# A change to a kernel

A Trainium2 kernel in Tile for eight cores. Each change is traced through the code before it is run; then its result is given, and at the end why.

## The inputs

From the reference program:

~~~python
D_MODEL = 1024
BATCH = 1
SEQ = 512
DEPTH = 1
CHUNK = 64
N_HEADS = 8
HEAD_DIM = 64
D_ATTN = N_HEADS * HEAD_DIM
LEFT_CHUNKS = 8
BAND = (LEFT_CHUNKS + 1) * CHUNK
REL_CLIP = 128
N_REL = 2 * REL_CLIP + 1
D_CONV = D_MODEL // 2
CONV_W = 31
N_BRANCH = 2
D_IN = 2 * D_CONV + 3 * D_ATTN + N_BRANCH * D_MODEL
PEER_HEADS = 8
PEER_NKEYS = 128
PEER_N = PEER_NKEYS * PEER_NKEYS
PEER_DQ = 256
PEER_DH = PEER_DQ // 2
PEER_TOPK = 16
PEER_BLOCK = 128
EPS = 1e-6
NEG_INF = -1e30
kernel_name = 'hybrid_conv_chunkattn_peer_adaln'
_drawn_inputs = setup_float32
def setup_float32(seed: int = 0) -> dict:
    key = jax.random.key(0)
    ks = jax.random.split(key, 24)
    f32 = jnp.float32
    def nrm(k, shape, scale):
        return jax.random.normal(k, shape, f32) * scale
    L, D = DEPTH, D_MODEL
    return {
        'x': nrm(ks[0], (BATCH, SEQ, D), 1.0),
        'c': nrm(ks[1], (BATCH, D), 1.0),
        'w_ada': nrm(ks[2], (L, D, 6 * D), 0.5 * D ** -0.5),
        'b_ada': nrm(ks[3], (L, 6 * D), 0.02),
        'norm1_g': 1.0 + nrm(ks[4], (L, D), 0.1),
        'norm2_g': 1.0 + nrm(ks[5], (L, D), 0.1),
        'w_in': nrm(ks[6], (L, D, D_IN), D ** -0.5),
        'conv_dw': nrm(ks[7], (L, CONV_W, D_CONV), CONV_W ** -0.5),
        'conv_b': nrm(ks[8], (L, D_CONV), 0.02),
        'conv_ln_g': 1.0 + nrm(ks[9], (L, D_CONV), 0.1),
        'conv_ln_b': nrm(ks[10], (L, D_CONV), 0.02),
        'w_conv_out': nrm(ks[11], (L, D_CONV, D), D_CONV ** -0.5),
        'q_norm_g': 1.0 + nrm(ks[12], (L, HEAD_DIM), 0.1),
        'k_norm_g': 1.0 + nrm(ks[13], (L, HEAD_DIM), 0.1),
        'rel_bias': nrm(ks[14], (L, N_HEADS, N_REL), 0.5),
        'w_attn_out': nrm(ks[15], (L, D_ATTN, D), D_ATTN ** -0.5),
        'w_out': nrm(ks[16], (L, D, D), D ** -0.5),
        'peer_wq': nrm(ks[17], (L, D, PEER_HEADS * PEER_DQ), D ** -0.5),
        'peer_keys': nrm(ks[18], (L, PEER_HEADS, 2, PEER_NKEYS, PEER_DH), PEER_DH ** -0.5),
        'peer_u': nrm(ks[19], (L, PEER_N, D), D ** -0.5),
        'peer_v': nrm(ks[20], (L, PEER_N, D), PEER_HEADS ** -0.5),
    }
def setup_float32(seed=0):
    import zlib
    import numpy as np
    out = dict(_drawn_inputs(seed))
    spreads = {}
    factors = {'b_ada': 4.096,
     'norm1_g': 4.14,
     'norm2_g': 2.697,
     'conv_b': 8.0,
     'conv_ln_g': 4.216,
     'conv_ln_b': 23.077,
     'q_norm_g': 8.0,
     'k_norm_g': 8.0,
     'rel_bias': 4.995}
    for name, (base, spread) in spreads.items():
        noise = np.random.default_rng([zlib.crc32(name.encode()), seed]).standard_normal(out[name].shape)
        drawn = base * np.exp(spread * noise) if base else spread * noise
        out[name] = __import__('jax').numpy.asarray(drawn.astype(out[name].dtype))
    for name, factor in factors.items():
        out[name] = (out[name] * factor).astype(out[name].dtype)
    return out
def setup_inputs():
    return {k: jnp.asarray(v).astype(jnp.bfloat16) for k, v in setup_float32(0).items()}
~~~

## The kernel

This version passes the check below. Parts that the changes do not touch are left out, as marked.

~~~python
from concourse import mybir
import concourse.bass as bass
from concourse.masks import make_identity
BF = mybir.dt.bfloat16
F32 = mybir.dt.float32
U32 = mybir.dt.uint32
ALU = mybir.AluOpType
AF = mybir.ActivationFunctionType
AX = mybir.AxisListType
EN = mybir.EngineType
GROUPS = [list(range(8))]
EPS = 1e-6
# ... lines 13 to 20 left out
def kernel(tc, ins, outs):
    nc = tc.nc
    V, S, T, P, Q = nc.vector, nc.scalar, nc.tensor, nc.gpsimd, nc.sync
    pid = nc.sync.partition_id()
    def exchange(dst, src, **kw):
        red = "reduce" in kw
        with tc.collective(replica_groups=GROUPS, shared_outs=[dst], shared_ins=[src] if red else [], sems=1) as cc:
            (r,) = cc.sems
            inc = cc.remote_dma_broadcast_einops(dst, src, remote_sem=r, **kw)
            cc.wait_inc(r, inc, acquire=[dst], acquire_for_writing=[src] if red else [])
    x, w_in = ins["x"], ins["w_in"]
    with tc.sbuf_pool(name="const", bufs=1) as cst, tc.sbuf_pool(name="big", bufs=1) as big, \
            tc.psum_pool(name="ps", bufs=8) as psp, tc.tile_pool(name="dr", bufs=1, space=bass.MemoryType.DRAM) as drp, \
            tc.manual_schedule(engines={EN.PE, EN.Activation, EN.DVE, EN.SP}):
        def bank(dt=F32):
            return psp.tile([128, 512] if dt == F32 else [128, 1024], dt, tag="b", name="b")
        wa = big.tile([128, 16384], BF, tag="r1", name="xa")
        xt = wa[:, 6144:10240].rearrange("p (t n) -> p t n", t=4)
        wab = wa[:, 10240:12288].rearrange("p (b n) -> p b n", b=8)
        wqkv = wa[:, 12288:13824].rearrange("p (b n) -> p b n", b=8)
# ... lines 41 to 47 stand in the diff
        keyT = cst.tile([128, 2, 128], BF, name="keyT")
        fr = tc.sbuf_pool(name="front", bufs=1)
        frp = fr.__enter__()
        ccol = frp.tile([128, 8], BF, name="ccol")
        S.dma_start(out=ccol[:], in_=ins["c"][0, :].rearrange("(p b) -> p b", b=8))
        brows = frp.tile([72, 128], BF, name="brows")
# ... lines 54 to 78 stand in the diff
        def loads_a():
            for j in range(4):
# ... lines 81 to 88 stand in the diff
            Q.dma_start(out=wao, in_=ins["w_attn_out"][0].rearrange("(b p) n -> p b n", p=128))
            for t in range(4):
                Q.dma_start(out=xo[16 * t:16 * t + 16, :], in_=x[0, bass.ds(pid * 16 + 128 * t, 16), :])
            Q.dma_start(out=wco, in_=ins["w_conv_out"][0].rearrange("(b p) n -> p b n", p=128))
        def load_u(g):
            Q.dma_start(out=ust[:, 4 * g:4 * g + 4, :],
                        in_=ins["peer_u"][0, 512 * g:512 * g + 512, :].rearrange("(i j) d -> j i d", j=128))
        def loads_b():
            for g in range(2):
                Q.dma_start(out=wot[:, 4 * g:4 * g + 4, :], in_=ins["w_out"][0, 512 * g:512 * g + 512, :].rearrange("(b p) n -> p b n", p=128))
            load_u(3)
            Q.dma_start(out=wqh[:], in_=ins["peer_wq"][0, :, bass.ds(pid * 256, 256)].rearrange("(b p) n -> p b n", p=128))
            Q.dma_start(out=kst[:], in_=ins["peer_keys"][0, bass.ds(pid, 1)].rearrange("h z k d -> k (h z) d"))
        ident = cst.tile([128, 128], BF, name="ident")
        make_identity(nc, ident[:])
        identf = cst.tile([128, 128], F32, name="identf")
        V.tensor_copy(out=identf[:], in_=ident[:])
        flip = cst.tile([128, 128], BF, name="flip")
        P.memset(flip[:], 0.0)
        P.affine_select(out=flip[:], in_=flip[:], compare_op=ALU.not_equal, fill=1.0, base=-127,
                        pattern=[[1, 128]], channel_multiplier=1)
        onesf = cst.tile([128, 128], F32, name="onesf")
# ... lines 111 to 115 left out
        epst = cst.tile([128, 1], F32, name="epst")
# ... lines 117 to 119 left out
        dmy = cst.tile([128, 1], F32, name="dmy")
# ... lines 121 to 123 left out
        chl = frp.tile([128, 8, 2], BF, name="chl")
        S.activation(out=cf[:, 0, :], in_=ccol[:], func=AF.Tanh, scale=0.5)
        S.activation(out=dmy[:], in_=epst[:], func=AF.Sqrt)
        V.scalar_tensor_tensor(out=cf[:, 1, :], in0=cf[:, 0, :], scalar=1.0, in1=ccol[:], op0=ALU.add, op1=ALU.mult)
        V.tensor_scalar(out=cf[:, 2, :], in0=cf[:, 1, :], scalar1=0.5, scalar2=None, op0=ALU.mult)
        V.tensor_copy(out=chl[:, :, 0], in_=cf[:, 2, :])
        V.tensor_tensor(out=chl[:, :, 1], in0=cf[:, 2, :], in1=chl[:, :, 0], op=ALU.subtract)
        frow = frp.tile([1, 640], BF, name="frow")
        V.tensor_copy(out=frow[:, 0:384], in_=rb[:, 256:257].to_broadcast([1, 384]))
        for k in range(2):
            pf = bank()
            pc = bank(BF)
            T.transpose(pc[:, 0:1], rb[:, 128 - 128 * k:256 - 128 * k], ident[0:1, 0:1])
            rc = frp.tile([128, 1], BF, name="rc%d" % k)
            V.tensor_copy(out=rc[:], in_=pc[:, 0:1])
            T.matmul(pf[0:1, 0:128], lhsT=rc[:], rhs=flip[:], start=True, stop=True)
            V.tensor_copy(out=frow[:, 384 + 128 * k:512 + 128 * k], in_=pf[0:1, 0:128])
        fdr = drp.tile([1, 640], BF, name="fdr")
        Q.dma_start(out=fdr[:], in_=frow[:])
        mb = frp.tile([128, 512], BF, name="mb")
        fap = fdr[:]
        Q.dma_start(out=mb[:], in_=bass.AP(fap.tensor, fap.offset, [[1, 128], [1, 512]]))
# ... lines 146 to 191 stand in the diff
        V.scalar_tensor_tensor(out=a1[:], in0=mod[:, 8:16], scalar=1.0, in1=bc[:, 48:56], op0=ALU.add, op1=ALU.mult)
        hh = f1p.tile([128, 8, 512], BF, name="hh")
        pq = [bank() for _ in range(4)]
        with tc.sbuf_pool(name="hp", bufs=4) as hp:
# ... lines 196 to 202 stand in the diff
            for b in range(8):
# ... lines 204 to 214 stand in the diff
        vv = frp.tile([128, 4, 64], BF, name="vv")
        for t in range(4):
            (S.copy if t % 2 else V.tensor_copy)(out=qk[:, t, :], in_=pq[t][:, 0:128])
        V.memset(mb[64:128, 448:512], -1.0e30)
        a2 = cst.tile([128, 8], F32, name="a2")
        ga1 = cst.tile([128, 8], F32, name="ga1")
        f2 = tc.sbuf_pool(name="f2", bufs=1, reuse_waits="tile")
        f2p = f2.__enter__()
        pab = [bank() for _ in range(2)]
        for j in (1, 0):
            for b in range(8):
                T.matmul(pab[j][:], lhsT=wab[:, b, 128 * j:128 * j + 128], rhs=hh[:, b, :], start=b == 0, stop=b == 7)
        sq = f1p.tile([128, 8, 64], F32, tag="rsb", name="sq")
        qk8 = qk[:].rearrange("p t (a d) -> p (t a) d", a=2)
        V.tensor_tensor(out=sq[:], in0=qk8, in1=qk8, op=ALU.mult)
        ssq = f2p.tile([128, 8], F32, name="ssq")
        V.tensor_reduce(out=ssq[:], in_=sq[:], axis=AX.X, op=ALU.add)
        rq = f2p.tile([128, 8], F32, name="rq")
        S.activation(out=rq[:], in_=ssq[:], func=AF.Sqrt, scale=1.0 / 64, bias=epst[:])
        gq = f2p.tile([128, 2, 64], F32, name="gq")
# ... lines 235 to 244 stand in the diff
                        in1=gq[:].unsqueeze(1).to_broadcast([128, 4, 2, 64]), op=ALU.mult)
        hl6 = f2p.tile([128, 4, 3, 2, 64], BF, name="hl6")
        V.tensor_copy(out=hl6[:, :, 0:2, 0, :], in_=qn[:])
# ... lines 248 to 253 stand in the diff
            for b in range(8):
                T.matmul(pg[:], lhsT=wgt[:, b, 128 * j:128 * j + 128], rhs=hh[:, b, :], start=b == 0, stop=b == 7)
            S.activation(out=gs[:, j, :].rearrange("p (s t k) -> p s t k", s=8, t=4),
                         in_=pg[:].rearrange("p (t s k) -> p s t k", t=4, s=8), func=AF.Tanh, scale=0.5)
        gate(0)
        qkT = f2p.tile([128, 3, 512], BF, name="qkT")
        for j in range(3):
            pt = bank(BF)
            for t in range(4):
                T.transpose(pt[:, 128 * t:128 * t + 128], hl6[:, t, j, :, :].rearrange("p a d -> p (a d)"), ident[:])
            if j == 1:
                S.copy(out=qkT[:, j, :], in_=pt[:, 0:512])
            else:
                V.tensor_copy(out=qkT[:, j, :], in_=pt[:, 0:512])
        ut = big.tile([128, 8, 16, 128], BF, tag="ut", name="ut")
        ublk = iter(range(16))
        def utr(*engines):
            for e in engines:
                i = next(ublk)
                pu = bank(BF)
# ... lines 274 to 280 stand in the diff
            n = 128 * t + 128
            psc = bank()
            T.matmul(psc[:, 0:n], lhsT=qkT[:, 0, 128 * t:n], rhs=qkT[:, 1, 0:n], start=True, stop=False)
            T.matmul(psc[:, 0:n], lhsT=qkT[:, 0, 128 * t:n], rhs=qkT[:, 2, 0:n], start=False, stop=False)
# ... lines 285 to 332 stand in the diff
            T.transpose(pt[:, 64 * b:64 * b + 64], xo[:, 128 * b:128 * b + 128], ident[0:64, 0:64])
# ... lines 334 to 375 stand in the diff
        m1 = f2p.tile([128, 8, 64], F32, name="m1")
        m2 = f2p.tile([128, 8, 64], F32, name="m2")
# ... lines 378 to 387 stand in the diff
                T.matmul(pw[:, 64 * d:64 * d + 64], lhsT=wot[:, j, 128 * d:128 * d + 128], rhs=mg[:, j, :], start=j == 0, stop=j == 7)
        x1T = cst.tile([128, 8, 64], F32, name="x1T")
# ... lines 390 to 404 stand in the diff
        V.tensor_tensor(out=m1[:], in0=m2[:], in1=r2[:].unsqueeze(1).to_broadcast([128, 8, 64]), op=ALU.mult)
        h2 = cst.tile([128, 8, 64], BF, name="h2")
        V.tensor_tensor(out=h2[:], in0=m1[:], in1=bc8(mod[:, 24:32]), op=ALU.add)
        h2a = cst.tile([128, 8, 8, 64], BF, name="h2a")
        exchange(h2a[:].rearrange("p r b l -> p r (b l)"), h2[:].rearrange("p b l -> p (b l)"), repeat="R p f -> S p R f")
        pk = bank(BF)
# ... lines 411 to 432 stand in the diff
        with tc.sbuf_pool(name="ex", bufs=1, reuse_waits="tile") as ex, tc.sbuf_pool(name="lp", bufs=1, reuse_waits="tile") as lp:
            vt = big.tile([128, 16, 1024], BF, tag="wv", name="vt")
            P.tensor_copy(out=vt[0:1, 0, 0:1], in_=h2a[0:1, 0, 0, 0:1])
            for i in range(0, 16, 4):
                Q.dma_start(out=vt[:, i:i + 4, :],
                            in_=ins["peer_v"][0, 128 * i:128 * i + 512, :].rearrange("(i j) d -> j i d", j=128))
            h2t = h2a[:].rearrange("p r b (t k) -> p b t r k", t=4)
            qT = ex.tile([128, 2, 512], BF, name="qT")
            for z in range(2):
                pqq = bank()
                for b in range(8):
                    T.matmul(pqq[:], lhsT=wqh[:, b, 128 * z:128 * z + 128], rhs=h2t[:, b], start=b == 0, stop=b == 7)
                (S.copy if z else V.tensor_copy)(out=qT[:, z, :], in_=pqq[:])
            psc = []
            for g in range(2):
                ps = bank()
# ... lines 449 to 452 left out
                psc.append(ps)
            r2t = big.tile([128, 2, 8192], BF, tag="r2", name="r2t")
            A = r2t[:, 0].rearrange("p (i t) -> p i t", i=16)
            oh = r2t[:, 1].rearrange("p (a z n k) -> p a z n k", a=2, z=2, n=128)
            xw = big.tile([128, 2, 4, 8, 16, 16], BF, tag="r1", name="xw")
            def act(i):
                pa = bank()
                for b in range(8):
                    T.matmul(pa[:], lhsT=ut[:, b, i, :], rhs=h2t[:, b], start=b == 0, stop=b == 7)
                S.activation(out=A[:, i, :], in_=pa[:], func=AF.Gelu)
            rows = [(0, 1, 16), (1, 1, 8), (2, 1, 5), (3, 1, 4), (4, 1, 3), (5, 3, 2), (8, 8, 1)]
            stm = ex.tile([128, 16, 16], BF, name="stm")
            dsm = ex.tile([128, 16, 16], BF, name="dsm")
            pos, last = 0, 0
            for a0, na, nb in rows:
                for q in range(na):
                    P.memset(stm[:, a0 + q, :], float(pos + nb * q))
# ... lines 470 to 476 stand in the diff
                si = lp.tile([128, m, 16], U32, name="si")
                ws_ = [lp.tile([128, 128], F32, name="wk%d" % j, bufs=1) for j in range(m)]
                src = lambda j: psc[tiles[j // 2] // 2][:, 256 * (tiles[j // 2] % 2) + 128 * (j % 2):][:, 0:128]
                for j in range(m):
                    V.max(out=sv[:, j, 0:8], in_=src(j))
# ... lines 482 to 492 left out
                for a0, na, nb in rows:
# ... lines 494 to 502 left out
                P.tensor_copy(out=dl[:, :, 0:1], in_=sf4[:, :, 0, 0:1])
                P.tensor_tensor(out=dl[:, :, 1:16], in0=sf4[:, :, 0, 1:16], in1=sf4[:, :, 0, 0:15], op=ALU.subtract)
                dlm = lp.tile([128, nt, 16, 16], BF, name="dlm")
                P.tensor_copy(out=dlm[:], in_=dl[:].unsqueeze(3).to_broadcast([128, nt, 16, 16]))
                sfm = lp.tile([128, nt, 16, 16], BF, name="sfm")
                P.tensor_copy(out=sfm[:], in_=sf4[:, :, 1, :].unsqueeze(3).to_broadcast([128, nt, 16, 16]))
# ... lines 509 to 512 left out
                    V.max(out=top[:, h, 0:8], in_=cand[:, h, :])
                for h in range(nt):
                    V.match_replace(out=wc[:, h, :], in_to_replace=top[:, h, 0:8], in_values=cand[:, h, :], imm_value=NEG)
                for h in range(nt):
                    V.max(out=top[:, h, 8:16], in_=wc[:, h, :])
# ... lines 518 to 523 stand in the diff
                for h in range(nt):
                    V.max_index(out=ti[:, h, 8:16], in_max=top[:, h, 8:16], in_values=wc[:, h, :])
                L = lp.tile([128, nt, 3, 16], BF, name="L")
                tf = lp.tile([128, nt, 16], BF, name="tf")
                V.tensor_copy(out=tf[:], in_=ti[:])
# ... lines 529 to 532 left out
                over = lambda t: t.unsqueeze(2).to_broadcast(g4)
                const = lambda t: t.unsqueeze(1).to_broadcast(g4)
                ak = "p h a k -> p h k a"
                V.tensor_tensor(out=ge[:], in0=over(tf[:]), in1=const(stm[:]), op=ALU.is_ge)
                V.tensor_tensor(out=pd[:], in0=ge[:], in1=const(dsm[:]), op=ALU.mult)
                with nc.allow_low_precision(reason="sums of key indices below 128 are exact"):
                    V.tensor_reduce(out=bk[:], in_=pd[:].rearrange(ak), axis=AX.X, op=ALU.add)
                    V.tensor_tensor(out=pd[:], in0=ge[:], in1=dlm[:], op=ALU.mult)
# ... lines 541 to 547 left out
                V.tensor_tensor(out=L[:, :, 2, :], in0=e[:], in1=es[:, 1, :].unsqueeze(2).to_broadcast([128, nt, 16]), op=ALU.mult)
                lr = lp.tile([16 * nt, 8, 48], BF, name="lr")
                exchange(lr[:], L[:].rearrange("p t q c -> p t (q c)"), rearrange="R (S k) t f -> S (t k) R f")
                return lr
            def lists(tiles, lr):
                n = 16 * len(tiles)
                pl = bank(BF)
                ls = lp.tile([n, 3, 8, 16], BF, name="ls")
                V.tensor_copy(out=ls[:], in_=lr[:].rearrange("p r (q c) -> p q r c", q=3))
                for q in range(3):
                    T.transpose(pl[:, n * q:n * q + n], ls[:, q].rearrange("p r c -> p (r c)"), ident[0:n, 0:n])
                lt = lp.tile([128, 3, n], BF, name="lt")
                V.tensor_copy(out=lt[:], in_=pl[:, 0:3 * n].rearrange("p (q l) -> p q l", q=3))
                return lt
            def onehots(t, lt, c):
                oi, oj = oh[:, t % 2, 0], oh[:, t % 2, 1]
                mid = lambda q: lt[:, q, 16 * c:16 * c + 16].unsqueeze(1).to_broadcast([128, 128, 16])
# ... lines 565 to 570 stand in the diff
                        k = 4 * g + q
                        T.matmul(pw[:, 128 * q:128 * q + 128], lhsT=oj[:, :, k], rhs=oi[:, :, k], start=True, stop=True)
                    S.copy(out=xw[:, 0, t, :, :, 4 * g:4 * g + 4], in_=pw[:].rearrange("p (t c i) -> p c i t", t=4, c=8))
                f = lambda a: a.rearrange("p r i l -> p r (i l)")
                exchange(f(xw[:, 1, t]), f(xw[:, 0, t]), rearrange="R p S f -> S p R f")
            def gated(t):
                av = A[:, :, 128 * t:128 * t + 128].rearrange("p i (r k) -> p i r k", r=8)
                V.tensor_tensor(out=av, in0=av, in1=xw[:, 1, t].rearrange("p r i k -> p i r k"), op=ALU.mult)
# ... lines 579 to 617 stand in the diff
~~~

## The check

Each version is built for the chip and then run in the instruction-level simulator with its race detector on. The run must end, and the outputs must be finite and agree with the reference within bounds. A version can fail by a data race, a semaphore race, a deadlock, NaN or inf, wrong values, a read of memory that it has not written, or a refusal by the build. The simulator fills memory that was never written with NaN and refuses most reads of bytes that still belong to an earlier tile. Tile gives a tile its slot at its first write; tiles of one tag take their slots in the order in which the code first writes them, while other ready work may be reordered; a deadlock over slots is found when the kernel is built. The race detector takes semaphore waits and drains, with what follows from them, as order. Queue order serves between TensorE's matmuls and transposes, except in the row-tile case below; on another engine it does not order a compute instruction's write after an earlier compute instruction's read, whatever the distance. It also counts as data races, when nothing orders them, two engines on one PSUM bank and 32-partition quadrant, reads included; two matmuls from different row tiles of one tiling mode into one bank and quadrant; and two Pool instructions in which different Q7 cores both read or both write the same 16 partitions, the cores being counted from each operand's start partition. A wait on an engine's compute instruction covers its earlier compute instructions. Most reads of SBUF or PSUM bytes last written under another tensor's name are refused, padding included.

## Change 1, to the kernel above

~~~diff
--- before.py
+++ after.py
@@ -41,7 +41,6 @@
         wgt = wa[:, 13824:15872].rearrange("p (b n) -> p b n", b=8)
         wad = wa[:, 0:6144].rearrange("p (b n) -> p b n", b=8)
         ust = big.tile([128, 16, 1024], BF, tag="r2", name="ust")
-        xr = big.tile([128, 8, 512], F32, tag="ut", name="xr")
         wy = big.tile([128, 16, 1024], BF, tag="wv", name="wy")
         wco, wao, wot = wy[:, 0:4, :], wy[:, 4:8, :], wy[:, 8:16, :]
         wqh = cst.tile([128, 8, 256], BF, name="wqh")
@@ -54,25 +53,28 @@
         rows_of = lambda n: ins[n][0, :].rearrange("(b p) -> b p", p=128)
         S.dma_start(out=brows[0:48, :], in_=rows_of("b_ada"))
         S.dma_start(out=brows[48:56, :], in_=rows_of("norm1_g"))
-        for t in range(4):
-            Q.dma_start(out=xt[:, t, :], in_=x[0, 128 * t:128 * t + 128, :])
         rb = frp.tile([1, 257], BF, name="rb")
         Q.dma_start(out=rb[:], in_=ins["rel_bias"][0, bass.ds(pid, 1), :])
+        for t in range(3):
+            Q.dma_start(out=xt[:, t, :], in_=x[0, 128 * t:128 * t + 128, :])
         for h in range(2):
             Q.dma_start(out=wad[:, :, 384 * h:384 * h + 384],
                         in_=ins["w_ada"][0, :, 384 * h:384 * h + 384].rearrange("(p b) n -> p b n", b=8))
+        Q.dma_start(out=xt[:, 3, :], in_=x[0, 384:512, :])
         def wcol(dst, base, n):
             Q.dma_start(out=dst, in_=w_in[0, :, bass.ds(pid * n + base, n)].rearrange("(b p) n -> p b n", p=128))
         for j in range(3):
             wcol(wqkv[:, :, 64 * j:64 * j + 64], 1024 + 512 * j, 64)
+        cw = frp.tile([16, 2, 64], BF, name="cw")
+        P.memset(cw[:], 0.0)
+        Q.dma_start(out=cw[0:15, :, :], in_=ins["conv_dw"][0, 0:30, bass.ds(pid * 64, 64)].rearrange("(a b) c -> a b c", b=2))
+        Q.dma_start(out=cw[15:16, 0, :], in_=ins["conv_dw"][0, 30:31, bass.ds(pid * 64, 64)])
         qkg = frp.tile([128, 2, 64], BF, name="qkg")
         for j, n in enumerate(("q_norm_g", "k_norm_g")):
             P.dma_start(out=qkg[:, j, :], in_=ins[n][0:1, :].to_broadcast([128, 64]))
         P.dma_start(out=brows[56:64, :], in_=rows_of("norm2_g"))
         P.dma_start(out=brows[64:68, :], in_=rows_of("conv_ln_g"))
         P.dma_start(out=brows[68:72, :], in_=rows_of("conv_ln_b"))
-        cw = frp.tile([16, 2, 64], BF, name="cw")
-        P.memset(cw[:], 0.0)
         cbrow = frp.tile([1, 64], BF, name="cbrow")
         xo = frp.tile([64, 1024], BF, name="xo")
         kst = frp.tile([128, 2, 128], BF, name="kst")
@@ -81,8 +83,6 @@
                 wcol(wab[:, :, 64 * j:64 * j + 64], 512 * (j // 2), 64)
             for j in range(2):
                 wcol(wgt[:, :, 128 * j:128 * j + 128], 2560 + 1024 * j, 128)
-            Q.dma_start(out=cw[0:15, :, :], in_=ins["conv_dw"][0, 0:30, bass.ds(pid * 64, 64)].rearrange("(a b) c -> a b c", b=2))
-            Q.dma_start(out=cw[15:16, 0, :], in_=ins["conv_dw"][0, 30:31, bass.ds(pid * 64, 64)])
             Q.dma_start(out=cbrow[:], in_=ins["conv_b"][0:1, bass.ds(pid * 64, 64)])
             for g in range(3):
                 load_u(g)
@@ -146,46 +146,61 @@
         f1 = tc.sbuf_pool(name="f1", bufs=1)
         f1p = f1.__enter__()
         ss = frp.tile([128, 4], F32, name="ss")
-        for t in range(4):
-            S.activation(out=xr[:, 6:8, :].rearrange("p b n -> p (b n)"), in_=xt[:, t, :], func=AF.Square, accum_out=ss[:, t:t + 1])
-        rs = frp.tile([128, 4], F32, name="rs")
-        S.activation(out=rs[:], in_=ss[:], func=AF.Sqrt, scale=1.0 / 1024, bias=epst[:])
-        V.reciprocal(out=rs[:], in_=rs[:])
-        dg = f1p.tile([128, 4, 128], F32, tag="dg", name="dg")
-        for t in range(4):
-            V.tensor_scalar(out=dg[:, t, :], in0=identf[:], scalar1=rs[:, t:t + 1], scalar2=None, op0=ALU.mult)
-        pts = []
+        rs = frp.tile([128, 3, 4], F32, name="rs")
+        rh = frp.tile([128, 4], BF, name="rh")
+        junk = f1p.tile([128, 1024], BF, tag="rsb", name="junk")
+        dg = f1p.tile([128, 4, 2, 128], BF, tag="dg", name="dg")
+        pm = bank()
+        def rms(t0, t1):
+            for t in range(t0, t1):
+                S.activation(out=junk[:], in_=xt[:, t, :], func=AF.Square, accum_out=ss[:, t:t + 1])
+            r = slice(t0, t1)
+            S.activation(out=rs[:, 0, r], in_=ss[:, r], func=AF.Sqrt, scale=1.0 / 1024, bias=epst[:])
+            V.reciprocal(out=rs[:, 0, r], in_=rs[:, 0, r])
+            V.tensor_copy(out=rh[:, r], in_=rs[:, 0, r])
+            V.tensor_copy(out=rs[:, 1, r], in_=rh[:, r])
+            V.tensor_tensor(out=rs[:, 2, r], in0=rs[:, 0, r], in1=rs[:, 1, r], op=ALU.subtract)
+            for t in range(t0, t1):
+                for z in range(2):
+                    V.tensor_scalar(out=dg[:, t, z, :], in0=ident[:], scalar1=rs[:, 1 + z, t:t + 1], scalar2=None, op0=ALU.mult)
+        def modcols(h):
+            for k in range(3 * h, 3 * h + 3):
+                for b in range(8):
+                    T.matmul(pm[:, 2 * k:2 * k + 2], lhsT=wad[:, b, 128 * k:128 * k + 128], rhs=chl[:, b, :], start=b == 0, stop=b == 7)
+        xrs = []
+        def scaled(b, r):
+            if b == len(xrs):
+                xrs.append(bank())
+            for t in r:
+                for z in range(2):
+                    T.matmul(xrs[b][:, 128 * t:128 * t + 128], lhsT=xt[:, t, 128 * b:128 * b + 128], rhs=dg[:, t, z, :], start=z == 0, stop=z == 1)
+        pt = bank(BF)
+        T.transpose(pt[:, 0:16], cw[:].rearrange("a b c -> a (b c)"), ident[0:16, 0:16])
+        wtap = frp.tile([128, 16], F32, name="wtap")
+        V.tensor_scalar(out=wtap[:], in0=pt[:, 0:16], scalar1=0.5, scalar2=None, op0=ALU.mult)
+        id2 = frp.tile([128, 64], BF, name="id2")
+        V.tensor_tensor(out=id2[:], in0=ident[:, 0:64], in1=ident[:, 64:128], op=ALU.add)
+        rms(0, 3)
+        modcols(0)
         for b in range(3):
-            pt = bank(BF)
-            for t in range(4):
-                T.transpose(pt[:, 128 * t:128 * t + 128], xt[:, t, 128 * b:128 * b + 128], ident[:])
-            pts.append(pt)
-        prs = bank()
-        for t in range(4):
-            T.matmul(prs[:, 128 * t:128 * t + 128], lhsT=onesf[:], rhs=dg[:, t, :], start=True, stop=True)
-        rsb = f1p.tile([128, 512], F32, tag="rsb", name="rsb")
-        S.copy(out=rsb[:], in_=prs[:])
-        pm = bank()
-        for k in range(6):
-            for b in range(8):
-                T.matmul(pm[:, 2 * k:2 * k + 2], lhsT=wad[:, b, 128 * k:128 * k + 128], rhs=chl[:, b, :], start=b == 0, stop=b == 7)
-        for b in range(3):
-            V.tensor_tensor(out=xr[:, b, :], in0=pts[b][:, 0:512], in1=rsb[:], op=ALU.mult)
+            scaled(b, range(3))
+        modcols(1)
         mc = frp.tile([128, 6], F32, name="mc")
         V.tensor_reduce(out=mc[:], in_=pm[:, 0:12].rearrange("p (k z) -> p k z", z=2), axis=AX.X, op=ALU.add)
         modx = cst.tile([128, 8, 6], F32, name="modx")
         exchange(modx[:], mc[:], repeat="R p f -> S p R f")
         V.tensor_copy(out=wab[0:1, 0, 0:1], in_=mc[0:1, 0:1])
         loads_a()
-        for b in range(3, 8):
-            pt = bank(BF)
-            for t in range(4):
-                T.transpose(pt[:, 128 * t:128 * t + 128], xt[:, t, 128 * b:128 * b + 128], ident[:])
-            V.tensor_tensor(out=xr[:, b, :], in0=pt[:, 0:512], in1=rsb[:], op=ALU.mult)
+        rms(3, 4)
+        dtap = frp.tile([128, 16, 64], BF, name="dtap")
+        V.tensor_tensor(out=dtap[:], in0=id2[:].unsqueeze(1).to_broadcast([128, 16, 64]),
+                        in1=wtap[:].unsqueeze(2).to_broadcast([128, 16, 64]), op=ALU.mult)
         pt = bank(BF)
         T.transpose(pt[:, 0:72], brows[:], ident[0:72, 0:72])
         bc = cst.tile([128, 72], F32, name="bc")
         V.tensor_copy(out=bc[:], in_=pt[:, 0:72])
+        for b in range(3):
+            scaled(b, range(3, 4))
         mod = cst.tile([128, 48], F32, name="mod")
         V.tensor_tensor(out=mod[:], in0=modx[:].rearrange("p r f -> p (r f)"), in1=bc[:, 0:48], op=ALU.add)
         a1 = cst.tile([128, 8], F32, name="a1")
@@ -196,7 +211,7 @@
             h32s = []
             def wide(b):
                 h32 = hp.tile([128, 512], F32, name="h32")
-                S.activation(out=h32[:], in_=xr[:, b, :], func=AF.Identity, scale=a1[:, b:b + 1], bias=mod[:, b:b + 1])
+                S.activation(out=h32[:], in_=xrs[b][:], func=AF.Identity, scale=a1[:, b:b + 1], bias=mod[:, b:b + 1])
                 h32s.append(h32)
             wide(0)
             wide(1)
@@ -204,11 +219,13 @@
                 if b + 2 < 8:
                     wide(b + 2)
                 h32 = h32s[b]
-                (S.copy if b in (2, 4, 6) else V.tensor_copy)(out=hh[:, b, :], in_=h32[:])
+                {1: S.copy, 5: S.copy, 3: P.tensor_copy, 6: P.tensor_copy}.get(b, V.tensor_copy)(out=hh[:, b, :], in_=h32[:])
                 hl = hp.tile([128, 512], BF, name="hl")
                 V.tensor_tensor(out=hl[:], in0=h32[:], in1=hh[:, b, :], op=ALU.subtract)
                 for t in range(4):
                     T.matmul(pq[t][:, 0:192], lhsT=hh[:, b, 128 * t:128 * t + 128], rhs=wqkv[:, b, :], start=b == 0, stop=False)
+                if b + 3 < 8:
+                    scaled(b + 3, range(4))
                 for t in range(4):
                     T.matmul(pq[t][:, 0:128], lhsT=hl[:, 128 * t:128 * t + 128], rhs=wqkv[:, b, 0:128], start=False, stop=b == 7)
         qk = frp.tile([128, 4, 128], F32, name="qk")
@@ -235,10 +252,17 @@
         V.tensor_scalar(out=gq[:, 0, :], in0=qkg[:, 0, :], scalar1=0.125, scalar2=None, op0=ALU.mult)
         V.tensor_copy(out=gq[:, 1, :], in_=qkg[:, 1, :])
         V.reciprocal(out=rq[:], in_=rq[:])
+        u2 = frp.tile([128, 544], BF, name="u2")
+        P.memset(u2[:], 0.0)
         tb = f1p.tile([128, 512], F32, tag="dg", name="tb")
+        tb1 = f2p.tile([64, 512], F32, name="tb1")
+        ta = f2p.tile([64, 512], F32, name="ta")
+        S.activation(out=tb[:], in_=pab[1][:], func=AF.Tanh, scale=0.5)
+        S.activation(out=tb1[:], in_=tb[0:64, :], func=AF.Identity, bias=onesf[0:64, 0:1])
+        S.copy(out=ta[:], in_=pab[0][0:64, :])
+        P.tensor_tensor(out=u2[0:64, 30:542], in0=tb1[:], in1=ta[:], op=ALU.mult)
         for t in range(4):
             S.copy(out=vv[:, t, :], in_=pq[t][:, 128:192])
-        S.activation(out=tb[:], in_=pab[1][:], func=AF.Tanh, scale=0.5)
         qn = f2p.tile([128, 4, 2, 64], F32, name="qn")
         V.tensor_tensor(out=sq[:], in0=qk8, in1=rq[:].unsqueeze(2).to_broadcast([128, 8, 64]), op=ALU.mult)
         V.tensor_tensor(out=qn[:], in0=sq[:].rearrange("p (t a) d -> p t a d", a=2),
@@ -248,6 +272,7 @@
         V.tensor_tensor(out=hl6[:, :, 0, 1, :], in0=qn[:, :, 0, :], in1=hl6[:, :, 0, 0, :], op=ALU.subtract)
         V.tensor_tensor(out=hl6[:, :, 2, 0, :], in0=qn[:, :, 1, :], in1=hl6[:, :, 1, 0, :], op=ALU.subtract)
         V.tensor_copy(out=hl6[:, :, 1:3, 1, :], in_=hl6[:, :, 1:3, 0, :])
+        V.scalar_tensor_tensor(out=u2[64:128, 29:541], in0=tb[64:128, :], scalar=1.0, in1=pab[0][64:128, :], op0=ALU.add, op1=ALU.mult)
         gs = f2p.tile([128, 2, 512], BF, name="gs")
         def gate(j):
             pg = bank()
@@ -274,7 +299,11 @@
                 for b in range(8):
                     T.transpose(pu[:, 128 * b:128 * b + 128], ust[:, i, 128 * b:128 * b + 128], ident[:])
                 (V.tensor_copy if e == "v" else S.copy)(out=ut[:, :, i, :], in_=pu[:].rearrange("p (b e) -> p b e", b=8))
-        send = frp.tile([128, 4, 128], BF, name="send")
+        gate(1)
+        gr = frp.tile([128, 8, 2, 64], BF, name="gr")
+        exchange(gr[:], gs[:], rearrange="R p g (S l) -> S p R g l")
+        send = frp.tile([128, 2, 4, 64], BF, name="send")
+        recv = frp.tile([64, 2, 8, 64], BF, name="recv")
         pr = f2p.tile([128, 4, 512], BF, name="pr")
         st = f2p.tile([128, 4, 3], F32, name="st")
         for t in range(4):
@@ -285,48 +314,36 @@
             T.matmul(psc[:, 0:n], lhsT=flip[:], rhs=mb[:, 512 - n:512], start=False, stop=True)
             V.tensor_reduce(out=st[:, t, 0:1], in_=psc[:, 0:n], axis=AX.X, op=ALU.max, negate=True)
             S.activation(out=pr[:, t, 0:n], in_=psc[:, 0:n], func=AF.Exp, bias=st[:, t, 0:1], accum_out=st[:, t, 1:2])
-            V.reciprocal(out=st[:, t, 2:3], in_=st[:, t, 1:2])
-        gate(1)
-        gr = frp.tile([128, 8, 2, 64], BF, name="gr")
-        exchange(gr[:], gs[:], rearrange="R p g (S l) -> S p R g l")
-        pt = bank(BF)
-        T.transpose(pt[:, 0:16], cw[:].rearrange("a b c -> a (b c)"), ident[0:16, 0:16])
-        wtap = frp.tile([128, 16], F32, name="wtap")
-        V.tensor_copy(out=wtap[:], in_=pt[:, 0:16])
-        id2 = frp.tile([128, 64], BF, name="id2")
-        V.tensor_tensor(out=id2[:], in0=ident[:, 0:64], in1=ident[:, 64:128], op=ALU.add)
-        dtap = frp.tile([128, 16, 64], BF, name="dtap")
-        u2 = frp.tile([128, 544], BF, name="u2")
-        P.memset(u2[:], 0.0)
-        pT = f2p.tile([128, 4, 4, 128], BF, name="pT")
-        po = bank()
-        for t in range(4):
-            pt = bank(BF)
-            for k in range(t + 1):
-                T.transpose(pt[:, 128 * k:128 * k + 128], pr[:, t, 128 * k:128 * k + 128], ident[:])
-            V.tensor_copy(out=pT[:, t, 0:t + 1, :], in_=pt[:, 0:128 * t + 128].rearrange("p (k q) -> p k q", q=128))
-            for k in range(t + 1):
-                T.matmul(po[:, 64 * t:64 * t + 64], lhsT=pT[:, t, k, :], rhs=vv[:, k, :], start=k == 0, stop=k == t)
-            V.tensor_scalar(out=send[:, t, 0:64], in0=po[:, 64 * t:64 * t + 64], scalar1=st[:, t, 2:3], scalar2=None, op0=ALU.mult)
-        V.scalar_tensor_tensor(out=u2[0:64, 30:542], in0=tb[0:64, :], scalar=1.0, in1=pab[0][0:64, :], op0=ALU.add, op1=ALU.mult)
-        V.scalar_tensor_tensor(out=u2[64:128, 29:541], in0=tb[64:128, :], scalar=1.0, in1=pab[0][64:128, :], op0=ALU.add, op1=ALU.mult)
-        V.tensor_scalar(out=wtap[:], in0=wtap[:], scalar1=0.5, scalar2=None, op0=ALU.mult)
-        V.tensor_tensor(out=dtap[:], in0=id2[:].unsqueeze(1).to_broadcast([128, 16, 64]),
-                        in1=wtap[:].unsqueeze(2).to_broadcast([128, 16, 64]), op=ALU.mult)
         pcv = bank()
         for t in range(4):
             for p in range(16):
                 T.matmul(pcv[:, 64 * t:64 * t + 64], lhsT=u2[:, 128 * t + 2 * p:128 * t + 2 * p + 128], rhs=dtap[:, p, :], start=p == 0, stop=False)
             T.matmul(pcv[:, 64 * t:64 * t + 64], lhsT=onesb[0:1, :], rhs=cbrow[:], start=False, stop=True)
-        S.copy(out=send[:, :, 64:128], in_=pcv[:, 0:256].rearrange("p (t c) -> p t c", t=4))
+        S.copy(out=send[:, 1], in_=pcv[:, 0:256].rearrange("p (t c) -> p t c", t=4))
+        exchange(recv[:, 1], send[:, 1], rearrange="R (S k) t c -> S (t k) R c")
+        V.reciprocal(out=st[:, :, 2], in_=st[:, :, 1])
+        pT = f2p.tile([128, 4, 4, 128], BF, name="pT")
+        po = bank()
+        def turn(t):
+            pt = bank(BF)
+            for k in range(t + 1):
+                T.transpose(pt[:, 128 * k:128 * k + 128], pr[:, t, 128 * k:128 * k + 128], ident[:])
+            V.tensor_copy(out=pT[:, t, 0:t + 1, :], in_=pt[:, 0:128 * t + 128].rearrange("p (k q) -> p k q", q=128))
+        turn(0)
+        for t in range(4):
+            if t < 3:
+                turn(t + 1)
+            for k in range(t + 1):
+                T.matmul(po[:, 64 * t:64 * t + 64], lhsT=pT[:, t, k, :], rhs=vv[:, k, :], start=k == 0, stop=k == t)
+        V.tensor_tensor(out=send[:, 0], in0=po[:, 0:256].rearrange("p (t c) -> p t c", t=4),
+                        in1=st[:, :, 2:3].to_broadcast([128, 4, 64]), op=ALU.mult)
+        exchange(recv[:, 0], send[:, 0], rearrange="R (S k) t c -> S (t k) R c")
+        V.tensor_copy(out=wot[0:1, 0, 0:1], in_=send[0:1, 0, 0, 0:1])
+        loads_b()
         f2.__exit__(None, None, None)
         f1.__exit__(None, None, None)
         f2 = tc.sbuf_pool(name="f3", bufs=1, reuse_waits="tile")
         f2p = f2.__enter__()
-        recv = f2p.tile([64, 8, 128], BF, name="recv")
-        exchange(recv[:], send[:], rearrange="R (S k) t c -> S (t k) R c")
-        V.tensor_copy(out=wot[0:1, 0, 0:1], in_=send[0:1, 0, 64:65])
-        loads_b()
         xoT = cst.tile([128, 8, 64], F32, name="xoT")
         pt = bank(BF)
         for b in range(8):
@@ -334,42 +351,38 @@
         S.copy(out=xoT[:], in_=pt[:, 0:512].rearrange("p (b l) -> p b l", b=8))
         V.scalar_tensor_tensor(out=a2[:], in0=mod[:, 32:40], scalar=1.0, in1=bc[:, 56:64], op0=ALU.add, op1=ALU.mult)
         V.tensor_scalar(out=ga1[:], in0=mod[:, 16:24], scalar1=0.5, scalar2=None, op0=ALU.mult)
-        lnh = f2p.tile([128, 2, 4], F32, name="lnh")
-        V.tensor_scalar(out=lnh[:], in0=bc[:, 64:72].rearrange("p (z j) -> p z j", z=2), scalar1=0.5, scalar2=None, op0=ALU.mult)
-        utr("v", "s", "v", "s", "v")
+        utr("s", "v")
         bns = f2p.tile([64, 6], F32, name="bns")
         mv = f2p.tile([64, 4], F32, name="mv")
-        yc = f2p.tile([64, 512], F32, name="yc")
-        ac = f2p.tile([64, 512], BF, name="ac")
-        V.tensor_copy(out=yc[:].rearrange("p (r c) -> p r c", r=8), in_=recv[:, :, 64:128])
-        S.copy(out=ac[:].rearrange("p (r c) -> p r c", r=8), in_=recv[:, :, 0:64])
-        V.bn_stats(out=bns[:], in_=yc[:])
+        rc_, ra_ = recv[:, 1].rearrange("p r c -> p (r c)"), recv[:, 0].rearrange("p r c -> p (r c)")
+        V.bn_stats(out=bns[:], in_=rc_)
         V.bn_aggr(out=mv[:, 0:2], in_=bns[:])
         P.tensor_scalar(out=mv[:, 2:3], in0=mv[:, 1:2], scalar1=EPS, scalar2=None, op0=ALU.add)
         P.tensor_tensor(out=mv[:, 3:4], in0=mv[:, 2:3], in1=mhalf[0:64, :], op=ALU.pow)
-        pa = bank(BF)
-        for j in range(4):
-            T.transpose(pa[:, 64 * j:64 * j + 64], ac[:, 128 * j:128 * j + 128], ident[0:64, 0:64])
-        aT = f2p.tile([128, 4, 64], BF, name="aT")
-        S.copy(out=aT[:], in_=pa[:, 0:256].rearrange("p (j l) -> p j l", j=4))
-        utr("s")
+        utr("s", "s")
         zc = f2p.tile([64, 512], BF, name="zc")
-        V.tensor_scalar(out=zc[:], in0=yc[:], scalar1=mv[:, 0:1], scalar2=mv[:, 3:4], op0=ALU.subtract, op1=ALU.mult)
+        V.tensor_scalar(out=zc[:], in0=rc_, scalar1=mv[:, 0:1], scalar2=mv[:, 3:4], op0=ALU.subtract, op1=ALU.mult)
         pz = bank(BF)
         for j in range(4):
             T.transpose(pz[:, 64 * j:64 * j + 64], zc[:, 128 * j:128 * j + 128], ident[0:64, 0:64])
+        lnb = lambda z: bc[:, 64 + 4 * z:68 + 4 * z].unsqueeze(2).to_broadcast([128, 4, 64])
+        tz = f2p.tile([128, 4, 64], F32, name="tz")
+        vz = f2p.tile([128, 4, 64], F32, name="vz")
+        V.tensor_tensor(out=vz[:], in0=pz[:, 0:256].rearrange("p (j l) -> p j l", j=4), in1=lnb(0), op=ALU.mult)
+        V.tensor_tensor(out=vz[:], in0=vz[:], in1=lnb(1), op=ALU.add)
+        S.activation(out=tz[:], in_=vz[:], func=AF.Tanh, scale=0.5)
+        pa = bank(BF)
+        for j in range(4):
+            T.transpose(pa[:, 64 * j:64 * j + 64], ra_[:, 128 * j:128 * j + 128], ident[0:64, 0:64])
+        aT = f2p.tile([128, 4, 64], BF, name="aT")
+        V.tensor_copy(out=aT[:], in_=pa[:, 0:256].rearrange("p (j l) -> p j l", j=4))
+        yT = f2p.tile([128, 4, 64], BF, name="yT")
+        V.scalar_tensor_tensor(out=yT[:], in0=tz[:], scalar=1.0, in1=vz[:], op0=ALU.add, op1=ALU.mult)
+        S.activation(out=dmy[:], in_=epst[:], func=AF.Sqrt)
         pya, pyc = bank(), bank()
         for d in range(8):
             for j in range(4):
                 T.matmul(pya[:, 64 * d:64 * d + 64], lhsT=wao[:, j, 128 * d:128 * d + 128], rhs=aT[:, j, :], start=j == 0, stop=j == 3)
-        tz = f2p.tile([128, 4, 64], F32, name="tz")
-        vz = f2p.tile([128, 4, 64], F32, name="vz")
-        for j in range(4):
-            S.activation(out=tz[:, j, :], in_=pz[:, 64 * j:64 * j + 64], func=AF.Tanh, scale=lnh[:, 0, j:j + 1], bias=lnh[:, 1, j:j + 1])
-            V.tensor_scalar(out=vz[:, j, :], in0=pz[:, 64 * j:64 * j + 64], scalar1=bc[:, 64 + j:65 + j], scalar2=bc[:, 68 + j:69 + j], op0=ALU.mult, op1=ALU.add)
-        S.activation(out=dmy[:], in_=epst[:], func=AF.Sqrt)
-        yT = f2p.tile([128, 4, 64], BF, name="yT")
-        V.scalar_tensor_tensor(out=yT[:], in0=tz[:], scalar=1.0, in1=vz[:], op0=ALU.add, op1=ALU.mult)
         for d in range(8):
             for j in range(4):
                 T.matmul(pyc[:, 64 * d:64 * d + 64], lhsT=wco[:, j, 128 * d:128 * d + 128], rhs=yT[:, j, :], start=j == 0, stop=j == 3)
@@ -378,10 +391,9 @@
         mg = f2p.tile([128, 8, 64], BF, name="mg")
         v8 = lambda t: t[:, 0:512].rearrange("p (d l) -> p d l", d=8)
         V.scalar_tensor_tensor(out=m2[:], in0=gr[:, :, 1, :], scalar=1.0, in1=v8(pya), op0=ALU.add, op1=ALU.mult)
-        utr("s")
         V.scalar_tensor_tensor(out=m1[:], in0=gr[:, :, 0, :], scalar=1.0, in1=v8(pyc), op0=ALU.add, op1=ALU.mult)
         V.scalar_tensor_tensor(out=mg[:], in0=m1[:], scalar=0.5, in1=m2[:], op0=ALU.mult, op1=ALU.add)
-        utr("s")
+        utr("s", "s", "s")
         pw = bank()
         for d in range(8):
             for j in range(8):
@@ -390,15 +402,12 @@
         bc8 = lambda t: t.unsqueeze(2).to_broadcast([128, 8, 64])
         V.tensor_tensor(out=m1[:], in0=v8(pw), in1=bc8(ga1[:]), op=ALU.mult)
         V.tensor_tensor(out=x1T[:], in0=m1[:], in1=xoT[:], op=ALU.add)
-        utr("s")
         s1 = f2p.tile([128, 8, 64], BF, name="s1")
         S.activation(out=s1[:], in_=x1T[:], func=AF.Square)
         V.tensor_tensor(out=m2[:], in0=x1T[:], in1=bc8(a2[:]), op=ALU.mult)
         pss = bank()
         for d in range(8):
             T.matmul(pss[:, 0:64], lhsT=meanb[:], rhs=s1[:, d, :], start=d == 0, stop=d == 7)
-        x1p = f2p.tile([128, 8, 4, 32], F32, name="x1p")
-        P.memset(x1p[:], 0.0)
         r2 = f2p.tile([128, 64], F32, name="r2")
         S.activation(out=r2[:], in_=pss[:, 0:64], func=AF.Sqrt, bias=epst[:])
         V.reciprocal(out=r2[:], in_=r2[:])
@@ -411,22 +420,9 @@
         for j in range(2):
             T.transpose(pk[:, 128 * j:128 * j + 128], kst[:, j, :], ident[:])
         V.tensor_copy(out=keyT[:], in_=pk[:, 0:256].rearrange("p (a b) -> p a b", a=2))
-        utr("v", "s", "v", "v", "s", "v", "v")
-        P.tensor_copy(out=x1p[:, :, :, 0:16], in_=x1T[:].rearrange("p d (t k) -> p d t k", t=4))
-        x1k = cst.tile([128, 1024], F32, name="x1k")
-        for n in range(2):
-            px = bank()
-            for j in range(4):
-                T.transpose(px[:, 128 * j:128 * j + 128], x1p[:, 4 * n + j].rearrange("p t k -> p (t k)"), identf[:])
-            (S.copy if n else V.tensor_copy)(out=x1k[:, 512 * n:512 * n + 512], in_=px[:])
-        ga2 = cst.tile([128, 1024], F32, name="ga2")
-        for n in range(2):
-            pg = bank()
-            for j in range(4):
-                dga = f2p.tile([128, 128], F32, name="dga%d" % (j % 2))
-                V.tensor_scalar(out=dga[:], in0=identf[:], scalar1=mod[:, 40 + 4 * n + j:41 + 4 * n + j], scalar2=None, op0=ALU.mult)
-                T.matmul(pg[:, 128 * j:128 * j + 128], lhsT=onesf[:], rhs=dga[:], start=True, stop=True)
-            S.copy(out=ga2[:, 512 * n:512 * n + 512], in_=pg[:])
+        rest = 16 - next(ublk)
+        ublk = iter(range(16 - rest, 16))
+        utr(*("vs" * 8)[:rest])
         S.activation(out=dmy[:], in_=epst[:], func=AF.Gelu)
         f2.__exit__(None, None, None)
         fr.__exit__(None, None, None)
@@ -470,7 +466,27 @@
                     P.memset(dsm[:, a0 + q, :], float(pos + nb * q - last))
                     last = pos + nb * q
                 pos += na * nb
-            def route(tiles):
+            def rows_x1():
+                x1p = ex.tile([128, 8, 4, 32], F32, name="x1p")
+                P.memset(x1p[:], 0.0)
+                P.tensor_copy(out=x1p[:, :, :, 0:16], in_=x1T[:].rearrange("p d (t k) -> p d t k", t=4))
+                for n in range(2):
+                    px = bank()
+                    for j in range(4):
+                        T.transpose(px[:, 128 * j:128 * j + 128], x1p[:, 4 * n + j].rearrange("p t k -> p (t k)"), identf[:])
+                    S.copy(out=x1k[:, 512 * n:512 * n + 512], in_=px[:])
+            def rows_ga2():
+                dga = ex.tile([128, 8, 128], F32, name="dga")
+                for j in range(8):
+                    P.tensor_scalar(out=dga[:, j], in0=identf[:], scalar1=mod[:, 40 + j:41 + j], scalar2=None, op0=ALU.mult)
+                for n in range(2):
+                    pg = bank()
+                    for j in range(4):
+                        T.matmul(pg[:, 128 * j:128 * j + 128], lhsT=onesf[:], rhs=dga[:, 4 * n + j], start=True, stop=True)
+                    S.copy(out=ga2[:, 512 * n:512 * n + 512], in_=pg[:])
+            x1k = cst.tile([128, 1024], F32, name="x1k")
+            ga2 = cst.tile([128, 1024], F32, name="ga2")
+            def route(tiles, mid):
                 nt = len(tiles)
                 m = 2 * nt
                 sv = lp.tile([128, m, 16], F32, name="sv")
@@ -518,6 +534,7 @@
                 e = lp.tile([128, nt, 16], F32, name="e")
                 es = lp.tile([128, 2, nt], F32, name="es")
                 V.tensor_tensor(out=e[:], in0=top[:], in1=top[:, :, 0:1].to_broadcast([128, nt, 16]), op=ALU.subtract)
+                mid()
                 S.activation(out=e[:], in_=e[:], func=AF.Exp)
                 for h in range(nt):
                     V.max_index(out=ti[:, h, 0:8], in_max=top[:, h, 0:8], in_values=cand[:, h, :])
@@ -565,6 +582,8 @@
                 V.tensor_tensor(out=oj, in0=iom[:], in1=mid(1), op=ALU.is_equal)
                 V.tensor_tensor(out=oi, in0=iom[:], in1=mid(0), op=ALU.is_equal)
                 V.tensor_tensor(out=oi, in0=oi, in1=mid(2), op=ALU.mult)
+            def spread(t):
+                oi, oj = oh[:, t % 2, 0], oh[:, t % 2, 1]
                 for g in range(4):
                     pw = bank()
                     for q in range(4):
@@ -579,39 +598,58 @@
             red = ex.tile([128, 1024], BF, name="red")
             fib = ex.tile([128, 1024], BF, name="fib")
             own = lambda a, t: a[32 * t:32 * t + 16, :]
-            def down(t):
+            def down(t, n):
+                acc = bank()
+                for i in range(16):
+                    T.matmul(acc[:], lhsT=A[:, i, 128 * t:128 * t + 128], rhs=vt[:, i, 512 * n:512 * n + 512], start=i == 0, stop=i == 15)
+                return acc
+            def reduced(t, accs, cols):
                 part = lp.tile([128, 1024], BF, name="part", bufs=2)
-                for n in range(2):
-                    acc = bank()
-                    for i in range(16):
-                        T.matmul(acc[:], lhsT=A[:, i, 128 * t:128 * t + 128], rhs=vt[:, i, 512 * n:512 * n + 512], start=i == 0, stop=i == 15)
-                    V.tensor_tensor(out=part[:, 512 * n:512 * n + 512], in0=acc[:], in1=ga2[:, 512 * n:512 * n + 512], op=ALU.mult)
-                exchange(own(red, t), part[:], reduce="R (S k) d -> S k d", op=ALU.add)
-            def final(t):
-                V.tensor_tensor(out=own(fib, t), in0=own(red, t), in1=own(x1k, t), op=ALU.add)
-                ev = every[32 * t:32 * t + 16]
-                exchange(ev, own(fib, t), repeat="R p f -> S p R f")
-                Q.dma_start(out=outs[0][0, 128 * t:128 * t + 128, :].rearrange("(r k) d -> k r d", r=8), in_=ev)
-            lr = route([0, 1, 2, 3])
-            for i in range(14):
-                act(i)
+                for c, acc in zip(cols, accs):
+                    V.tensor_tensor(out=part[:, c:c + 512], in0=acc[:], in1=ga2[:, c:c + 512], op=ALU.mult)
+                c = slice(cols[0], cols[-1] + 512)
+                exchange(own(red, t)[:, c], part[:, c], reduce="R (S k) d -> S k d", op=ALU.add)
+            def final(t, c0=0, c1=1024):
+                c = slice(c0, c1)
+                V.tensor_tensor(out=own(fib, t)[:, c], in0=own(red, t)[:, c], in1=own(x1k, t)[:, c], op=ALU.add)
+                ev = every[32 * t:32 * t + 16, :, c]
+                exchange(ev, own(fib, t)[:, c], repeat="R p f -> S p R f")
+                Q.dma_start(out=outs[0][0, 128 * t:128 * t + 128, c].rearrange("(r k) d -> k r d", r=8), in_=ev)
+            nxt = iter(range(16))
+            acts = lambda n: [act(next(nxt)) for _ in range(n)]
+            lr = route([0, 1, 2, 3], lambda: acts(7))
+            rows_x1()
+            acts(3)
+            rows_ga2()
+            acts(3)
             lt = lists([0, 1, 2, 3], lr)
-            for i in range(14, 16):
-                act(i)
-            every = big.tile([128, 8, 1024], BF, tag="ut", name="every")
+            acts(1)
             onehots(0, lt, 0)
             onehots(1, lt, 1)
+            spread(0)
+            acts(2)
+            spread(1)
+            every = big.tile([128, 8, 1024], BF, tag="ut", name="every")
             gated(0)
-            down(0)
             onehots(2, lt, 2)
+            a0 = [down(0, 0), down(0, 1)]
+            spread(2)
             gated(1)
-            down(1)
             onehots(3, lt, 3)
+            a1_ = [down(1, 0), down(1, 1)]
+            spread(3)
+            reduced(0, a0, [0, 512])
             gated(2)
+            a2_ = [down(2, 0), down(2, 1)]
+            reduced(1, a1_, [0, 512])
+            gated(3)
             final(0)
-            down(2)
-            gated(3)
+            reduced(2, a2_, [0, 512])
             final(1)
-            down(3)
+            b0 = down(3, 0)
+            reduced(3, [b0], [0])
             final(2)
-            final(3)
+            b1 = down(3, 1)
+            reduced(3, [b1], [512])
+            final(3, 0, 512)
+            final(3, 512, 1024)
~~~

### Trace

1. Hunks in order.
- Tile `xr` (tag `ut`) goes.
- The loads are reordered: `xt` block 3 comes after `wad`, and the `cw` DMAs move up from `loads_a`.
- `rs`, `rh`, `junk` (tag `rsb`) and a bf16 `dg` replace `rsb`/`xr`; `pm`, `xrs` are PSUM banks.
- `wide` reads `xrs[b]`; Pool casts two `hh` blocks.
- `tb1` and `ta` join f2; Pool writes half of `u2`.
- `gate(1)`, `gr` and the conv move up; `send`/`recv` split in two, with `recv` now in `front`.
- The layer norm is redone and `utr` redistributed.
- `x1p`, `dga` move to `ex`.
- `route` takes `mid`; `spread`, `down`, `reduced` and `final` are split.

2. Can eight banks carry the front? Live before the loop: `xrs[0..2]` is 3, then `pq` adds 4, making 7. At b=0, `scaled(3)` makes 8. At b=1, `scaled(4)` needs a slot; `wide(0)`, issued before the loop, frees `xrs[0]`. At b=4, `scaled(7)` uses one that `wide(3)` freed. `wide(7)` at b=5 finds `xrs[7]` appended. `pm` ends with the `mc` reduce. No cycle appears.

3. Accumulation bits: `scaled` runs z=0 with start, then z=1, one 128-column group at a time. By the Trainium skill's PSUM page, a start clears bits over the whole bank, not data. Each earlier group has finished by then, including when `range(3, 4)` comes late. `pm` is likewise sequential across `modcols(0)` and `modcols(1)`.

4. Values of the scale: `rs[:,1]` is the bf16 round of the reciprocal and `rs[:,2]` the remainder. `dg[:,t,0]` and `dg[:,t,1]` are diagonals of each, so `xt.T @ dg` summed over z gives the transposed, scaled x. `junk` is 1024×2 = 2048 bytes, as `sq` under the same tag; `dg` is 4·2·128·2 = 2048, as `tb`. Their last uses (`rms(3, 4)`, `scaled(7)`) precede `sq` and `tb` in program order.

5. `cw` is zeroed by Pool, then both DMAs fill rows 0–14 and 15; the transpose reads 16 rows. `wtap` takes the 0.5 at once. Every byte is written before it is read.

6. `u2`: memset of all 128 partitions, then Pool on 0–63 from `tb1` and `ta`, both SBUF, so the engine stays out of PSUM. VectorE writes 64–127 from `tb` and `pab[0][64:128]`, only one of them PSUM. ScalarE reads `pab[0][0:64]` in other quadrants. Both Pool instructions start at partition 0, so core k keeps the same partitions.

7. `send`/`recv`: `send[:, 1]` is [128,4,64]; with S=8, k=16, t=4 the destination is [64,8,64], which is `recv[:, 1]`. `po` is scaled by `st[:,:,2:3]` broadcast, formed by one reciprocal after all four `accum_out` columns. `rc_` and `ra_` flatten (r c) to 512, legal for `bn_stats` as before. `vz` is g·z+b and `tz` its half-scaled tanh, the same formula as the removed loop.

8. `utr`: 2+2+3 = 7 blocks; `next(ublk)` returns 7, `rest` is 9, and the rebound iterator yields 7–15. All 16 blocks of `ut` are written.

9. Tail: acts are 7+3+3+1+2 = 16, all issued before `gated(0)`. PSUM: `a0` holds 2, `spread(2)` rotates, `a1_` makes 4 held, `spread(3)` rotates through the other 4 by `S.copy`, then `reduced(0)` frees 2. `onehots(2)` overwrites `oh` slot 0 after `spread(0)`, a tracked dependency. `reduced(3, ...)` makes two `part` tiles and reads only the half written.

10. Space grows during f2: `tb1` and `ta` add 4096 bytes and `recv` 2048 to regions live there. Does it fit? Bytes per partition follow.
- `big`: four tags of 32768 = 131072.
- `const`, printed: 28424, namely `wqh` 4096, `h2a` 8192, `x1k` and `ga2` 8192, `xoT` and `x1T` 4096, `h2` 1024, `keyT`, `ident`, `identf`, `flip`, `onesf` 2048, small columns 776.
- `onesb` and `meanb` serve as 128-wide lhsT, so at least 512.

Sum 160008.

11. `front`: `ccol`, `brows`, `rb`, `cw`, `qkg`, `cbrow`, `xo`, `kst` about 4032; `chl`, `frow`, `rc0/1`, `mb` about 2400; `ss`, `rs`, `rh`, `wtap`, `id2`, `dtap`, `mc` about 2400; `qk` 2048, `vv` 512, `u2` 1088, `gr` 2048, `send` 1024, `recv` 2048. About 17600. f1: `hh` 8192 + 2048 + 2048 = 12288. f2: `tb1` 2048, `ta` 2048, `gq` 512, `qn` 2048, `hl6` 3072, `gs` 2048, `qkT` 3072, `pr` 4096, `pT` 4096, small 128 = 23168.

12. Total 160008+17600+12288+23168 = 213064. The Trainium skill's SBUF page gives 224−16, about 208 KiB usable: 212992. The tiles counted so far reach it, and `iom`, read as `iom[:]` against [128,128,16] operands, has its definition left out. No printed line of `ex` or `lp` makes it, so `const` is likely: 4096 more, about 217160. The passing version, 6.1 KiB smaller, comes to roughly 211000 and fits.

13. Does a later `const` tile count this early? `front`, `f1`, `f2` enter and exit last in, first out, above `cst` and `big`, which fits reserved regions. If the builder places tiles only while live, `h2a`, `x1k` and `ga2` would not count and the sum would fit. The printed lines do not settle that.

14. Weighing: order, banks, shapes and values close. The remaining fault is the f2-time byte total, past the usable SBUF by some 4 KiB if whole pools are reserved; the build would report it before any run. The forecast is a refusal for lack of space, with a pass as the close alternative.

Verdict before the run: the build refuses it (chance of passing: 45 in 100).

### Result

The version was refused by the build.

~~~text
ValueError: Not enough space for pool "f2" with 22.625 kb per partition, max_allocated=0 in MemoryType.SB. There was 18.21875 kb per partition left
Pool allocated at kernel.py:277
~~~

## Trying a fix

Steps 10 to 12 found it: `f2` asks 22.625 kb, 18.21875 are left, so 4.40625 kb must go. `tb1` and `ta` free only 4 kb. The repair must also pair short-lived `f2` tiles with later ones, leaving Pool's product and the early `recv` alone.

~~~diff
--- before.py
+++ after.py
@@ -256,13 +256,12 @@
         P.memset(u2[:], 0.0)
         tb = f1p.tile([128, 512], F32, tag="dg", name="tb")
-        tb1 = f2p.tile([64, 512], F32, name="tb1")
-        ta = f2p.tile([64, 512], F32, name="ta")
+        ta = f2p.tile([64, 512], F32, tag="tapr", name="ta")
         S.activation(out=tb[:], in_=pab[1][:], func=AF.Tanh, scale=0.5)
-        S.activation(out=tb1[:], in_=tb[0:64, :], func=AF.Identity, bias=onesf[0:64, 0:1])
+        S.activation(out=tb[0:64, :], in_=tb[0:64, :], func=AF.Identity, bias=onesf[0:64, 0:1])
         S.copy(out=ta[:], in_=pab[0][0:64, :])
-        P.tensor_tensor(out=u2[0:64, 30:542], in0=tb1[:], in1=ta[:], op=ALU.mult)
+        P.tensor_tensor(out=u2[0:64, 30:542], in0=tb[0:64, :], in1=ta[:], op=ALU.mult)
         for t in range(4):
             S.copy(out=vv[:, t, :], in_=pq[t][:, 128:192])
-        qn = f2p.tile([128, 4, 2, 64], F32, name="qn")
+        qn = f2p.tile([128, 4, 2, 64], F32, tag="qnpT", name="qn")
         V.tensor_tensor(out=sq[:], in0=qk8, in1=rq[:].unsqueeze(2).to_broadcast([128, 8, 64]), op=ALU.mult)
         V.tensor_tensor(out=qn[:], in0=sq[:].rearrange("p (t a) d -> p t a d", a=2),
@@ -305,5 +304,5 @@
         send = frp.tile([128, 2, 4, 64], BF, name="send")
         recv = frp.tile([64, 2, 8, 64], BF, name="recv")
-        pr = f2p.tile([128, 4, 512], BF, name="pr")
+        pr = f2p.tile([128, 4, 512], BF, tag="tapr", name="pr")
         st = f2p.tile([128, 4, 3], F32, name="st")
         for t in range(4):
@@ -323,5 +322,5 @@
         exchange(recv[:, 1], send[:, 1], rearrange="R (S k) t c -> S (t k) R c")
         V.reciprocal(out=st[:, :, 2], in_=st[:, :, 1])
-        pT = f2p.tile([128, 4, 4, 128], BF, name="pT")
+        pT = f2p.tile([128, 4, 4, 128], BF, tag="qnpT", name="pT")
         po = bank()
         def turn(t):
~~~

Three savings of 2048 bytes bring `f2` to 16.625 kb under the 18.21875 left. `ta` ends before `pr` begins, and `qn` before `pT`, so the shared slots make no cycle. `tb` keeps its upper half for VectorE. The main risk is a fault the refusal hid: the space of `ex` and `lp`, which partly rests on left-out lines, or an ordering fault around the split exchanges in the tail. Chance of passing: 66 in 100.

The patched version passed the check.

The run confirms that `f2` and the later pools fit and that the shared slots build and pass, though not on a chip. The patch cures the fault: the bytes are really freed. The first write of `pr` now waits for Pool's product, the last use of `ta`. "must also pair" is too strong: `recv` could instead share the slot of `qk`, of equal size and dead after the second product into `sq`; by the count that would do, but it was not run. No hunk was run alone.

## Why change 1 failed

A pool is placed whole, at the sum of its tags with their `bufs`, so `pr` and `pT` count although they are written later. That rule follows from the refusal, whose size equals the sum of all tiles of `f2`.

Before the change `f2` took 19,072 bytes, and about 2,112 fewer were held in `front`. By this count some 1,700 bytes were to spare, and that margin was the protection.

On a chip. The build refuses this version, so no program exists and nothing reaches a chip.

The trace in hindsight. Steps 10 to 12 decided it, and the `f2` sum of step 11 is exact.

Step 12 partly rested on a guess, that `iom` of 4,096 bytes stands in `const`; its definition is left out. Without it the sum of 213,064 passes the usable 208 KiB, about 212,800, by only about 200. With it the excess is about 4,300, against a true shortfall of 4,512.

Step 13's doubt, whether later `const` tiles count this early, is as good as settled: of 208 KiB, 194,336 bytes were taken outside `f2`, against the trace's 189,896 with the late tiles counted. Without `h2a`, `x1k` and `ga2` the gap would be 16,384 wider. The patched version passed with the lines of steps 2 to 5 and 7 to 9 unchanged but for the slots of `pT`, `pr` and `qn`; in step 6, Pool's product now reads `tb` in place of `tb1`.

To carry over. When a change adds tiles to a pool, or moves one into a pool that stays open, sum in bytes every pool open at the tightest point, with later tiles of open pools counted and each tag taken once, at its largest tile times its `bufs`, against the usable 208 KiB per partition.
